# A change to a kernel

A Trainium2 kernel in raw Bass. Each change is traced through the code before it is run; then its result is given, and at the end why.

## The inputs

From the reference program:

~~~python
D_MODEL = 1024
BATCH = 1
SEQ = 256
DEPTH = 2
GRID_W = 64
CTX_LEN = 256
MLA_HEADS = 8
MLA_NOPE = 64
MLA_ROPE = 32
MLA_V = 64
MLA_Q_LORA = 256
MLA_KV_LORA = 128
MLA_SCALE = (MLA_NOPE + MLA_ROPE) ** -0.5
NA_HEADS = 4
NA_HEAD_DIM = 64
NA_WIN_R = 8
NA_WIN_C = 16
NA_COL_BLOCK = 16
NA_KEY_COLS = 32
NA_SCALE = NA_HEAD_DIM ** -0.5
FT_GROUPS = 4
FT_GROUP_DIM = 64
N_EXPERTS = 16
N_GROUPS = 4
EXPERTS_PER_GROUP = N_EXPERTS // N_GROUPS
TOP_K = 2
EXPERT_FF = 256
ROPE_THETA = 10000.0
NORM_EPS = 1e-6
Q_BLOCK = 128
NEG_INF = -1e30
N_BRANCH = 3
MLA_WIDTH = MLA_HEADS * MLA_V
NA_WIDTH = NA_HEADS * NA_HEAD_DIM
FT_WIDTH = FT_GROUPS * FT_GROUP_DIM
IN_SPLITS = (MLA_Q_LORA, MLA_KV_LORA, MLA_ROPE, NA_WIDTH, NA_WIDTH, NA_WIDTH, FT_WIDTH)
IN_WIDTH = sum(IN_SPLITS)
kernel_name = 'hybrid_mla_natten_fnet_groupmoe_block'
_drawn_inputs = setup_inputs
def setup_inputs(seed: int = 0) -> dict:
    key = jax.random.key(seed)
    ks = jax.random.split(key, 32)
    cnt = [0]
    def nrm(shape, scale):
        k = ks[cnt[0]]
        cnt[0] += 1
        return jax.random.normal(k, shape, jnp.float32) * scale
    D = D_MODEL
    L = DEPTH
    return {
        'x': nrm((BATCH, SEQ, D), 1.0),
        'c': nrm((BATCH, D), 1.0),
        'ctx': nrm((BATCH, CTX_LEN, D), 1.0),
        'c_ctx': nrm((D,), 1.0),
        'w_ada': nrm((L, D, 6 * D), 0.5 * D ** -0.5),
        'b_ada': nrm((L, 6 * D), 0.02),
        'norm1_g': 1.0 + nrm((L, D), 0.05),
        'norm2_g': 1.0 + nrm((L, D), 0.05),
        'w_in': nrm((L, D, IN_WIDTH), D ** -0.5),
        'q_norm_g': 1.0 + nrm((L, MLA_Q_LORA), 0.05),
        'w_q_up': nrm((L, MLA_Q_LORA, MLA_HEADS * (MLA_NOPE + MLA_ROPE)), MLA_Q_LORA ** -0.5),
        'kv_norm_g': 1.0 + nrm((L, MLA_KV_LORA), 0.05),
        'w_kv_up': nrm((L, MLA_KV_LORA, MLA_HEADS * (MLA_NOPE + MLA_V)), MLA_KV_LORA ** -0.5),
        'na_rpb': nrm((L, NA_HEADS, 2 * NA_WIN_R - 1, 2 * NA_WIN_C - 1), 0.1),
        'w_gate': nrm((L, D, N_BRANCH * D), D ** -0.5),
        'b_gate': nrm((L, N_BRANCH * D), 0.02),
        'w_br_mla': nrm((L, MLA_WIDTH, D), MLA_WIDTH ** -0.5),
        'w_br_na': nrm((L, NA_WIDTH, D), NA_WIDTH ** -0.5),
        'w_br_ft': nrm((L, FT_WIDTH, D), FT_WIDTH ** -0.5),
        'w_out': nrm((L, D, D), D ** -0.5),
        'router_w': nrm((D, N_EXPERTS), D ** -0.5),
        'router_bias': nrm((N_EXPERTS,), 0.01),
        'w_e_gate': nrm((L, N_EXPERTS, D, EXPERT_FF), D ** -0.5),
        'w_e_up': nrm((L, N_EXPERTS, D, EXPERT_FF), D ** -0.5),
        'w_e_down': nrm((L, N_EXPERTS, EXPERT_FF, D), EXPERT_FF ** -0.5),
        'final_norm_g': 1.0 + nrm((D,), 0.05),
    }
def setup_inputs(seed=0):
    import zlib
    import numpy as np
    out = dict(_drawn_inputs(seed))
    spreads = {}
    factors = {'q_norm_g': 6.754, 'kv_norm_g': 8.0, 'na_rpb': 8.0, 'b_gate': 5.925}
    for name, (base, spread) in spreads.items():
        noise = np.random.default_rng([zlib.crc32(name.encode()), seed]).standard_normal(out[name].shape)
        drawn = base * np.exp(spread * noise) if base else spread * noise
        out[name] = jnp.asarray(drawn.astype(out[name].dtype))
    for name, factor in factors.items():
        out[name] = (out[name] * factor).astype(out[name].dtype)
    return out
~~~

## The kernel

This version passes the check below. Parts that the changes do not touch are left out, as marked.

~~~python
from contextlib import ExitStack
import concourse.bass as bass
from concourse import mybir
import numpy as np
F32 = mybir.dt.float32
F32R = mybir.dt.float32r
ALU = mybir.AluOpType
ACT = mybir.ActivationFunctionType
AX = mybir.AxisListType.X
P = 128
D = 1024
KB = D // P
S_LAT = 256
S_CTX = 256
T = S_LAT + S_CTX
# ... lines 16 to 22 left out
N_EXP, N_GRP = 16, 4
PER_GRP = N_EXP // N_GRP
# ... lines 25 to 31 left out
CW = 256
# ... lines 33 to 35 left out
N_MERGE = D // CW
N_OUT = D // CW
# ... lines 38 to 41 left out
N_MIX = N_IN + N_UP + 4 * N_MERGE + N_OUT
V_BADA, V_N1, V_N2, V_BG, V_QG, V_KVG = 0, 48, 56, 64, 88, 90
V_LAYER = 91
V_C = DEPTH * V_LAYER
# ... lines 46 to 52 stand in the diff
        base = nc.sbuf_base + (-nc.sbuf_base) % 64
        at = [base]
        def place(name, shape, dt, off=None):
            size = 4 * int(np.prod(shape[1:]))
            o = at[0] if off is None else off
            if off is None:
                at[0] += size + (-size) % 32
            return nc.alloc_sbuf_tensor_at(name, shape, dt, offset=o)
# ... lines 61 to 64 left out
        xc = nc.alloc_sbuf_tensor_at("xc", [P, KB, T], F32, offset=h_at)
        xtok = nc.alloc_sbuf_tensor_at("xtok", [P, T // P, D], F32, offset=h_at + 4 * KB * T)
# ... lines 67 to 71 left out
        sq = place("sq", [P, 2, T], F32)
        rinv = place("rinv", [P, T], F32)
        vec = place("vec", [P, V_ALL], F32)
        ident = place("ident", [P, P], F32)
# ... lines 76 to 82 stand in the diff
        junk = place("junk", [P, 8], F32)
        of_stream = nc.alloc_sbuf_tensor_at("of_stream", [P, 8], F32R, offset=at[0] - 32)
        smx = place("smx", [P, 2, 8], F32)
        lower_of = place("lower_of", [P, 4, 4], F32)
        before = place("before", [P, P], F32)
# ... lines 88 to 91 left out
        A0 = at[0]
        K1 = 1024
# ... lines 94 to 111 left out
        fpq = [place("fpq", [P, 512], F32, A0 + 89 * K1), rinv]
# ... lines 113 to 119 left out
        htok_hi = place("htok_hi", [P, 4, D], F32R, A0)
        htok_lo = place("htok_lo", [P, 4, D], F32R, A0 + 16 * K1)
        y_hi = place("y_hi", [P, 4, D], F32R, A0)
        y_lo = place("y_lo", [P, 4, D], F32R, A0 + 16 * K1)
        yx_hi = nc.alloc_sbuf_tensor_at("yx_hi", [P, 3, D], F32R, offset=h_at)
        yx_lo = nc.alloc_sbuf_tensor_at("yx_lo", [P, 3, D], F32R, offset=h_at + 16 * K1)
# ... lines 126 to 129 left out
        rt = place("rt", [P, 14, 4, N_EXP], F32, R0)
        shw = place("shw", [P, 2, KB, N_EXP], F32, R0)
        pairs6 = place("pairs6", [P, 4, 4, 8], F32, R0 + 2 * 256)
# ... lines 133 to 147 stand in the diff
        gsl = place("gsl", [P, 7, 4], F32, S0 + 192)
        over = place("over", [P, 4, 3], F32, S0 + 320)
        ahead = place("ahead", [P, 4], F32, S0 + 384)
# ... lines 151 to 159 left out
        bank = [ctx.enter_context(nc.psum_tensor(f"bank{i}", [P, 512], F32)) for i in range(8)]
        def sem(name):
            return ctx.enter_context(nc.semaphore(name))
        full = [sem(f"bank_full{i}") for i in range(8)]
        free = [sem(f"bank_free{i}") for i in range(8)]
# ... lines 165 to 177 left out
        xc_done = sem("xc_done")
        z_done = sem("z_done")
        stream_done = sem("stream_done")
# ... lines 181 to 186 stand in the diff
        gxhi_done = sem("gxhi_done")
        spread_done = sem("spread_done")
        spread_used = sem("spread_used")
# ... lines 190 to 196 left out
        sum_done = sem("sum_done")
# ... lines 198 to 215 left out
        mlo_done = sem("mlo_done")
# ... lines 217 to 230 left out
        pick_done = sem("pick_done")
# ... lines 232 to 237 left out
        def results(n, banks=None, chunk=False):
            got = []
            for i in range(n):
                b = banks[i] if banks else turn[0] % 8
                if not banks:
                    turn[0] += 1
                got.append((b, held[b]))
                if chunk:
                    of_chunk[b].append(held[b])
                held[b] += 1
            return got
        def nth(b, was):
            return was + 1 - sum(n < was for n in of_chunk[b])
# ... lines 251 to 266 left out
        for l in range(DEPTH):
# ... lines 268 to 270 left out
            s["naq"] = results(2, chunk=True)
            s["qss"], s["kvss"] = results(1), results(1)
            s["nak"], s["navu"] = results(2, chunk=True), results(4, chunk=True)
            s["qup"], s["kup"], s["vup"], s["ftp"], s["fto"] = [], [], [], [], []
            for g in range(4):
                s["qup"] += results(1) + results(1, chunk=(g == 3))
                if g < n_ft:
                    s["ftp"] += results(1)
                if 1 <= g <= n_ft:
                    s["fto"] += results(1)
            s["kup"] += results(2)
            if n_ft == 4:
                s["fto"] += results(1)
            s["kup"] += results(1) + results(1, chunk=True)
            s["vup"] += results(3) + results(1, chunk=True)
            its = items(l)
            s["S"] = [results(2, [2 * (i % 2), 2 * (i % 2) + 1]) for i in range(len(its))]
            s["PT"] = [results(nk // 2, [4, 5]) for _, _, _, _, nk in its]
            s["O"] = [results(1, [6])[0] for i in range(len(its) // 2)]
# ... lines 290 to 294 left out
            for j in range(N_MERGE):
                gate, lead = results(6, chunk=True), results(2, chunk=True)
                c0, c1 = results(1, chunk=True) + results(1), results(2, chunk=True)
# ... lines 298 to 304 stand in the diff
            n_ext = nq // P - 1
            n_it = 4 * (4 + n_ext)
            s["n_ext"], s["n_it"] = n_ext, n_it
            s["warm"] = results(1, [1], chunk=True)
            s["rank"] = results(1, [0])
            s["ind"] = results(2, [0, 1]) if l == 0 else []
            s["gs"] = [results(1, [2 + kb % 6])[0] for kb in range(KB)]
            s["gsl"], s["row"] = results(1, [5]), results(1, [6])
            s["gu"] = [results(1, [i % 2], chunk=True)[0] for i in range(n_it)]
            s["hdT"] = [results(1, [2 + i % 2])[0] for i in range(n_it)]
            s["Y"] = [results(2, [4, 5], chunk=True) for u in range(4 + n_ext)]
            s["gx"] = [results(1, [6 + i % 2])[0] for i in range(KB)]
            s["back"] = [results(1, [6 + i % 2])[0] for i in range(KB - 2)]
            s["back"] += [results(1, [i % 2])[0] for i in range(2)]
            s["back"] += [results(1, [6 + i % 2])[0] for i in range(KB - 2)]
            plan.append(s)
        last_norm = results(2, chunk=True)
# ... lines 322 to 332 left out
        first = {}
# ... lines 334 to 405 left out
        def _(sp):
            sp.dma_start(vec[:], vecs).then_inc(vec_in, 16)
# ... lines 408 to 436 left out
        def _(pool):
            nc.gpsimd.memset(ident[:], 0.0).then_inc(consts, 1)
            nc.gpsimd.memset(ones[:], 1.0).then_inc(consts, 1)
# ... lines 440 to 442 left out
            nc.gpsimd.affine_select(out=ident[:], in_=ident[:], compare_op=ALU.not_equal, fill=1.0, base=0,
                                    pattern=[[-1, P]], channel_multiplier=1).then_inc(consts, 1)
            pool.wait_ge(consts, 4)
            nc.gpsimd.affine_select(out=before[:], in_=ones[:], compare_op=ALU.is_gt, fill=0.0, base=0,
# ... lines 447 to 451 left out
            nc.gpsimd.affine_select(out=lower_of[:], in_=ones[:, 0:16].rearrange("p (i j) -> p i j", j=4), compare_op=ALU.is_gt,
# ... lines 453 to 460 left out
            for l in range(DEPTH):
# ... lines 462 to 467 left out
                pool.dma_start(fd[:], dft[:, 1024:1280].rearrange("p (a n) -> p a n", a=2)).then_inc(cst_in[l], 16)
                pool.dma_start(nab[:], biases[l]).then_inc(nab_in[l], 16)
# ... lines 470 to 475 stand in the diff
        @block.scalar
        def _(act):
            n_sq = [0]
            n_norm = [0]
            def half_high(g):
# ... lines 481 to 485 left out
                nc.scalar.copy(w_hi[:, g % N_HI, :], raw[:, ring_slot[c], o:o + HALF]).then_inc(hi_done, 1)
# ... lines 487 to 491 left out
            def square(src):
# ... lines 493 to 495 left out
                nc.scalar.activation(sq[:, n % 2, 0:src.shape[-1]], src, ACT.Square).then_inc(sq_done, 1)
                n_sq[0] += 1
            def root(res, n, width):
                b, was = res
                act.wait_ge(full[b], nth(b, was))
                ins = nc.scalar.activation(rinv[:, 0:n], bank[b][:, 0:n], ACT.Sqrt, bias=eps[:, 0:1], scale=1.0 / width)
# ... lines 502 to 505 left out
            def norm_root(res, nt):
                act.wait_ge(sum_done, n_norm[0])
                nc.scalar.activation(rs[:, 0:nt // P], bank[res[0][0]][:, 0:nt // P], ACT.Sqrt, bias=eps[:, 0:1],
                                     scale=1.0 / D).then_inc(free[res[0][0]], 1)
            def block_square(kb, nt):
                if kb >= 2:
                    act.wait_ge(acc_done, acc_from(n_norm[0]) + max(kb - 2, 1))
                nc.scalar.activation(sq[:, kb % 2, 0:nt], x[:, kb, 0:nt], ACT.Square).then_inc(nsq_done, 1)
# ... lines 514 to 519 left out
            def mod_rows(g):
# ... lines 521 to 523 left out
                nc.scalar.copy(group_rows(g), bank[group_bank(g)][:]).then_inc(ada_rows, 1)
# ... lines 525 to 542 left out
            def token_block(l, kb, nt):
                b, was = plan[l]["tok"][kb]
                act.wait_ge(full[b], nth(b, was))
# ... lines 546 to 549 left out
            nc.scalar.activation(cs[:, 8:8 + KB * N_COND].rearrange("p (k n) -> p k n", n=N_COND)[:, :, 0:2],
                                 vec[:, V_C:V_C + 2 * KB].rearrange("p (k s) -> p k s", s=2), ACT.Silu).then_inc(cs_done, 1)
# ... lines 552 to 559 left out
            for l in range(DEPTH):
# ... lines 561 to 569 left out
                for i, (b, was) in enumerate(L["qlat"]):
                    nc.scalar.copy(lat[:, i, 0:nq], bank[b][:, 0:nq]).then_inc(lat_done, 1)
                    square(bank[b][:, 0:nq])
                    act.wait_ge(sq_done, n_sq[0])
                    act.sem_inc(free[b], 1)
                b, was = L["kvlat"][0]
                nc.scalar.copy(lat[:, 2, :], bank[b][:]).then_inc(lat_done, 1)
# ... lines 577 to 579 left out
                act.sem_inc(free[b], 1)
# ... lines 581 to 589 left out
                def lat_high(i):
                    n = nq if i < 2 else T
                    act.wait_ge(latn_done, 3 * l + i + 1)
                    nc.scalar.copy(lat_hi[:, i, 0:n], lat[:, i, 0:n]).then_inc(lathi_done, 1)
# ... lines 594 to 599 left out
                for i, (b, was) in enumerate(L["nak"]):
                    nc.scalar.copy(nak[:, i, :], bank[b][:]).then_inc(free[b], 1)
                high(s0 + 6)
                chunk_done(s0 + 5)
                for i in range(0, nq // P, 2):
                    b, was = L["navu"][i]
                    nc.scalar.copy(u[:, i, :], bank[b][:, CW:2 * CW]).then_inc(ua_done, 1)
                high(s0 + 7)
                for i in (0, 2):
                    b, was = L["navu"][i]
                    nc.scalar.copy(nav[:, i, :], bank[b][:, 0:CW]).then_inc(free[b], 1)
                def spectrum(g):
                    b, was = L["ftp"][g]
                    act.wait_ge(full[b], nth(b, was))
                    nc.scalar.copy(fpq[g % 2][:], bank[b][:]).then_inc(free[b], 1)
                def fourier_high(g):
                    b, was = L["fto"][g]
                    act.wait_ge(full[b], nth(b, was))
                    t0 = (g // 2) * S_LAT
                    nc.scalar.copy(o_sp[:, 6 + g % 2, 0, t0:t0 + S_LAT], bank[b][:, 0:S_LAT]).then_inc(ohi_done, 1)
                def keys(i):
                    b, was = L["kup"][i]
                    act.wait_ge(full[b], nth(b, was))
                    nc.scalar.copy(k[0:64, 2 * i, :], bank[b][0:64, :])
                    nc.scalar.copy(k[0:64, 2 * i + 1, :], bank[b][64:128, :]).then_inc(free[b], 1)
# ... lines 625 to 634 left out
                for i in (0, 2):
                    b, was = L["vup"][i]
                    act.wait_ge(full[b], nth(b, was))
                    nc.scalar.copy(v[:, i, :], bank[b][:]).then_inc(free[b], 1)
# ... lines 639 to 649 left out
                def turned(i):
                    for half, (b, was) in enumerate(L["PT"][i]):
                        act.wait_ge(full[b], nth(b, was))
                        nc.scalar.copy(probT[:, i % 2, 2 * half:2 * half + 2, :], bank[b][:].rearrange("p (k q) -> p k q", k=2))\
                          .then_inc(free[b], 1)
                def out_high(i):
                    kind, h, q0, k0, nk = its[i]
                    b, was = L["O"][i // 2]
                    act.wait_ge(full[b], nth(b, was))
                    ob = h // 2 + (0 if kind == "mla" else 4)
                    nc.scalar.copy(o_sp[:, ob, 0, q0:q0 + S_LAT], bank[b][:, 0:S_LAT]).then_inc(ohi_done, 1)
# ... lines 661 to 680 left out
                for j in range(N_MERGE):
                    M = L["merge"][j]
                    for a in range(3):
# ... lines 684 to 686 left out
                        for c in range(2):
                            b, was = M["gate"][2 * a + c]
                            if j > 0:
                                act.wait_ge(mlo_done, 2 * (N_MERGE * l + j))
                            col = lay + V_BG + 8 * a + 2 * j + c
                            nc.scalar.activation(g3[:, a, c, 0:nq], bank[b][:, 0:nq], ACT.Sigmoid,
                                                 bias=vec[:, col:col + 1]).then_inc(free[b], 1)
                    for c in range(2):
                        half_high(2 * s + 4 + c)
                        act.wait_ge(m_done, 2 * (N_MERGE * l + j) + c + 1)
                        nc.scalar.copy(m_hi[:, 2 * j + c, 0:nq], g3[:, 0, c, 0:nq]).then_inc(mhi_done, 1)
# ... lines 698 to 700 left out
                for j in range(N_OUT):
                    if j > 0:
                        block_squares(L["out"][j - 1], (2 * j - 2, 2 * j - 1), nq)
                    half_high(2 * s + 4)
                    if j > 0:
                        token_block(l, 2 * j - 2, nt)
# ... lines 707 to 718 stand in the diff
                preload(ACT.Sigmoid)
                act.wait_ge(z_done, l + 1)
                nc.scalar.activation(rt[:, 0, 0:nt, :], rt[:, 1, 0:nt, :], ACT.Sigmoid).then_inc(sc_done, 1)
# ... lines 722 to 729 left out
                half_high(2 * s + 5)
                n_it, n_ext = L["n_it"], L["n_ext"]
# ... lines 732 to 738 stand in the diff
                    return nc.scalar.activation(to[:, kb, 0:n], bank[b][:, 0:n], ACT.Identity, bias=mod[:, l, 24 + kb, 0:1])
                if ns == 2:
                    slot_rows(0, 0, 512)
                for kb in range(KB):
                    b, was = L["gs"][kb]
                    act.wait_ge(full[b], nth(b, was))
# ... lines 745 to 750 left out
                def extra_high(kb):
                    b, was = L["gx"][kb]
                    act.wait_ge(full[b], nth(b, was))
# ... lines 754 to 758 left out
                def hidden_high(i):
                    b, was = L["hdT"][i]
                    act.wait_ge(full[b], nth(b, was))
                    nc.scalar.copy(hdT_hi[:, i % 2, :], bank[b][:, 0:FF]).then_inc(hdhi_done, 1)
                def rows_high(u):
                    chunk_done(down_chunk(l, 4 * u + 3))
                    to = y_hi[:, u, :] if u < 4 else yx_hi[:, u - 4, :]
                    for c in range(2):
                        b, was = L["Y"][u][c]
                        nc.scalar.copy(to[:, c * 512:(c + 1) * 512], bank[b][:]).then_inc(yhi_done, 1)
                for i in range(n_it + 1):
# ... lines 770 to 791 left out
                    if i == 0:
                        b, was = L["row"][0]
                        act.wait_ge(full[b], nth(b, was))
                        nc.scalar.copy(sbr[:, 0:nq], bank[b][:, 0:nq]).then_inc(free[b], 1)
# ... lines 796 to 802 left out
        def _(dve):
            n_link = [0]
            def link(ins):
                n_link[0] += 1
                ins.then_inc(chain, 1)
                dve.wait_ge(chain, n_link[0])
# ... lines 809 to 819 left out
            def gather_square(n, kb, nt):
# ... lines 821 to 823 left out
                nc.vector.tensor_tensor(rinv[:, 0:nt], sq[:, 0, 0:nt] if kb == 1 else rinv[:, 0:nt], sq[:, kb % 2, 0:nt],
                                        ALU.add).then_inc(acc_done, 1)
# ... lines 826 to 834 left out
            def norm(l, nt):
# ... lines 836 to 883 left out
                dve.sem_inc(free[b], 1)
            def modulated(g):
                dve.wait_ge(ada_turned, g + 1)
                b = group_bank(g)
                if g < n_early:
                    for a, (l, c) in enumerate(pairs[g]):
                        o = l * V_LAYER + V_BADA + 2 * c
                        ins = nc.vector.tensor_tensor(mod[:, l, 2 * c:2 * c + 2, :],
                                                      bank[b][:, 4 * a:4 * a + 4].rearrange("p (m s) -> p m s", s=2),
                                                      vec[:, o:o + 2].rearrange("p (m o) -> p m o", o=1)
                                                      .to_broadcast([P, 2, 2]), ALU.add)
                else:
# ... lines 896 to 898 left out
                    for r in range(n):
                        ins = nc.vector.tensor_tensor(
                            mod[:, l, 2 * c + 4 * r:2 * c + 4 * r + 4, :],
                            bank[b][:, 0:8 * n].rearrange("p (a w) -> p a w", w=2 * n)[:, :, 2 * r:2 * r + 2],
                            vec[:, o + 4 * r:o + 4 * r + 4].rearrange("p (a o) -> p a o", o=1).to_broadcast([P, 4, 2]), ALU.add)
                ins.then_inc(ada_mod, 1)
            def coefficients(l, which, k0, k1):
                o = l * V_LAYER + V_N1 + 8 * which
                dve.wait_ge(ada_mod, k1 // 2 if (l, which) == (0, 0) else ada_upto[0 if which == 0 else l])
                link(nc.vector.scalar_tensor_tensor(
                    out=coef[:, l, which, k0:k1, :], in0=mod[:, l, 24 * which + 8 + k0:24 * which + 8 + k1, :], scalar=1.0,
# ... lines 910 to 918 stand in the diff
                gather_square(0, kb, T)
            norm(0, T)
            for l in range(DEPTH):
                nq = T if l == 0 else S_LAT
                L = plan[l]
                s0 = first["in", l]
# ... lines 925 to 932 left out
                link(nc.vector.tensor_tensor(tmp[0:64, 1, :], bank[b][64:128, :], rp[64:128, 1, :], ALU.mult))
                dve.sem_inc(free[b], 1)
                nc.vector.tensor_tensor(k[64:128, 0, :], tmp[0:64, 0, :], tmp[0:64, 1, :], ALU.add)\
# ... lines 936 to 939 left out
                link(nc.vector.reciprocal(rinv[:, 0:nq], rinv[:, 0:nq]))
                dve.wait_ge(lat_done, 3 * l + 3)
                for i in range(2):
                    nc.vector.scalar_tensor_tensor(out=lat[:, i, 0:nq], in0=lat[:, i, 0:nq],
                                                   scalar=vec[:, lay + V_QG + i:lay + V_QG + i + 1],
                                                   in1=rinv[:, 0:nq], op0=ALU.mult, op1=ALU.mult)\
# ... lines 946 to 955 left out
                nc.vector.scalar_tensor_tensor(out=lat[:, 2, :], in0=lat[:, 2, :],
                                               scalar=vec[:, lay + V_KVG:lay + V_KVG + 1],
                                               in1=rinv[:], op0=ALU.mult, op1=ALU.mult).then_inc(latn_done, 1)
# ... lines 959 to 972 left out
                def query(h):
                    b, was = L["qup"][h]
                    if h < HEADS - 1:
                        dve.wait_ge(full[b], nth(b, was))
# ... lines 977 to 987 left out
                def keys(i):
                    b, was = L["kup"][i]
                    if i == 1:
                        dve.wait_ge(full[b], nth(b, was))
# ... lines 992 to 1005 left out
                dve.wait_ge(full[b], nth(b, was))
# ... lines 1007 to 1013 left out
                def maxima(i):
# ... lines 1015 to 1018 left out
                    for qb in range(2):
                        b, was = L["S"][i][qb]
                        dve.wait_ge(full[b], nth(b, was))
# ... lines 1022 to 1067 left out
                for j in range(N_MERGE):
# ... lines 1069 to 1085 left out
                    def merged_low(c):
                        dve.wait_ge(mhi_done, 2 * (N_MERGE * l + j) + c + 1)
                        nc.vector.tensor_tensor(m_lo[:, 2 * j + c, 0:nq], g3[:, 0, c, 0:nq],
                                                m_hi[:, 2 * j + c, 0:nq].bitcast(F32), ALU.subtract)\
                          .then_inc(mlo_done, 1)
# ... lines 1091 to 1095 left out
                    dve.wait_ge(full[b], nth(b, was))
# ... lines 1097 to 1116 left out
                nc.vector.tensor_reduce(shift[:], shw[:].rearrange("p s k e -> p s e k"), AX, ALU.add).then_inc(shw_done, 1)
                n_norm = 2 * l + 1
                for j in range(N_OUT):
# ... lines 1120 to 1125 left out
                    for c in range(2):
                        b, was = L["out"][j][c]
                        if c == 0:
                            dve.wait_ge(full[b], nth(b, was))
                        else:
                            chunk_done(s)
                        for st in range(ns):
                            t = slice(st * S_LAT, (st + 1) * S_LAT)
                            ins = nc.vector.scalar_tensor_tensor(
                                out=x[:, 2 * j + c, t], in0=bank[b][:, t], scalar=mod[:, l, 16 + 2 * j + c, st:st + 1],
                                in1=x[:, 2 * j + c, t], op0=ALU.mult, op1=ALU.add)
                        ins.then_inc(free[b], 1)
                        dve.wait_ge(free[b], was + 1)
                        for st in range(ns):
                            t = slice(st * S_LAT, (st + 1) * S_LAT)
                            ins = nc.vector.tensor_scalar(xc[:, 2 * j + c, t], x[:, 2 * j + c, t],
                                                          coef[:, l, 1, 2 * j + c, st:st + 1], None, ALU.mult)
                        ins.then_inc(xc_done, 1)
                    if j == 1:
                        b, was = L["shift"]
                        dve.wait_ge(full[b], nth(b, was))
                        nc.vector.tensor_copy(shift[:], bank[b][:, 0:2 * N_EXP].rearrange("p (s e) -> p s e", e=N_EXP))\
                          .then_inc(free[b], 1)
                    s += 1
                dve.sem_inc(x_done, 1)
                n_it, n_ext = L["n_it"], L["n_ext"]
                def R(i):
                    return rt[:, i, 0:nt, :]
# ... lines 1154 to 1159 left out
                def tt(o, a, b_, op):
                    link(nc.vector.tensor_tensor(o, a, b_, op))
                def total(o, i):
# ... lines 1163 to 1170 stand in the diff
                nc.vector.tensor_tensor(by_stream, by_stream, shift[:, 0:ns, :].rearrange("p s (o e) -> p s o e", o=1)
                                        .to_broadcast([P, ns, nt // ns, N_EXP]), ALU.add).then_inc(z_done, 1)
                dve.wait_ge(sc_done, l + 1)
                tt(R(1), R(0), over_t(vec[:, V_RB:V_RB + N_EXP]), ALU.add)
                sel, pr = G(R(1)), pairs6[:, 0:nt]
                nc.vector.tensor_tensor(pr[:, :, :, 0:3], sel[:, :, :, 0:3], sel[:, :, :, 1:4], ALU.add)
                nc.vector.tensor_tensor(pr[:, :, :, 3:5], sel[:, :, :, 0:2], sel[:, :, :, 2:4], ALU.add)
                tt(pr[:, :, :, 5:6], sel[:, :, :, 0:1], sel[:, :, :, 3:4], ALU.add)
                link(nc.vector.tensor_reduce(H(6, 0, 4), pr[:, :, :, 0:6], AX, ALU.max))
                def beaten(o, v):
# ... lines 1181 to 1183 left out
                    tt(wins[:, 0:nt, :, 4:8], vj, vi, ALU.is_equal)
                    tt(wins[:, 0:nt, :, 4:8], wins[:, 0:nt, :, 4:8],
# ... lines 1186 to 1193 left out
                link(nc.vector.memset(cum[:, 0:4], 0.0))
                for t in range(nt):
                    ins = nc.vector.tensor_tensor(cum[:, 4 * t + 4:4 * t + 8], cum[:, 4 * t:4 * t + 4], gm[:, t, :], ALU.add)
# ... lines 1197 to 1204 left out
                dve.wait_ge(full[b], nth(b, was))
# ... lines 1206 to 1217 left out
                nc.vector.tensor_tensor(H(12, 0, 4), H(12, 0, 4), rank, ALU.add).then_inc(free[b], 1)
                dve.wait_ge(free[b], was + 1)
                tt(H(12, 0, 4), H(12, 0, 4), gm, ALU.mult)
                nc.vector.tensor_reduce(slot[:, 0:nt], H(12, 0, 4), AX, ALU.add).then_inc(slot_done, 1)
# ... lines 1222 to 1276 left out
                def unit_gates():
                    b, was = L["gsl"][0]
                    dve.wait_ge(full[b], nth(b, was))
# ... lines 1280 to 1312 left out
                def onto_x(m, b, was):
                    dve.wait_ge(full[b], nth(b, was))
# ... lines 1315 to 1359 left out
                dve.sem_inc(x_done, 1)
                dve.sem_inc(moe_end, 1)
# ... lines 1362 to 1369 left out
        def _(pe):
            n_sq = [0]
            def claim(res):
                b, was = res
                if was:
                    pe.wait_ge(free[b], was)
# ... lines 1376 to 1379 left out
            def sums(res, n_blocks, nt):
# ... lines 1381 to 1389 left out
                pe.sem_inc(full[b], 1)
            def norm_sum(res, n, nt):
# ... lines 1392 to 1402 left out
                ins.then_inc(sum_done, 1)
# ... lines 1404 to 1462 left out
            pe.wait_ge(pick_done, 1)
# ... lines 1464 to 1471 left out
            for l in range(DEPTH):
# ... lines 1473 to 1655 left out
                for j in range(N_MERGE):
# ... lines 1657 to 1662 left out
                    for half in range(2):
                        pe.wait_ge(lo_done, 2 * s + half + 1)
                        for c in range(2):
                            for a, (k0, k1) in (((0, (0, 4)),), ((1, (4, 6)), (2, (6, 8))))[half]:
                                b, was = M["br"][c][a]
                                claim((b, was))
# ... lines 1669 to 1676 left out
                nt, n_it, n_ext = nq // P, L["n_it"], L["n_ext"]
                n_unit, ns = 4 + n_ext, nq // S_LAT
                bs, wass = L["norm2"][0]
# ... lines 1680 to 1696 stand in the diff
                    claim((b, was))
                    pe.wait_ge(sh2_done, l + 1)
                    for kb in range(4):
                        ins = nc.tensor.matmul(bank[b][0:4, kb * P:(kb + 1) * P], sh2[:, 4 * a + kb, :].bitcast(F32), ident[:],
                                               start=True, stop=True)
                    ins.then_inc(full[b], 1)
                for j in range(N_OUT):
                    for res in L["out"][j]:
                        claim(res)
                    for a in range(2):
                        pe.wait_ge(lo_done, 2 * s + a + 1)
                        for c, (b, was) in enumerate(L["out"][j]):
                            for kb in range(4 * a, 4 * a + 4):
                                pe.wait_ge(mlo_done, 8 * l + kb + 1)
# ... lines 1711 to 1716 left out
                        if a == 0 and j == 1:
                            b, was = L["shift"]
                            claim((b, was))
                            pe.wait_ge(shw_done, l + 1)
                            nc.tensor.matmul(bank[b][:, 0:2 * N_EXP], ones[:], shift[:].rearrange("p s e -> p (s e)"),
                                             start=True, stop=True).then_inc(full[b], 1)
# ... lines 1723 to 1743 stand in the diff
                def filler(n):
                    for _ in range(n):
                        nc.tensor.matmul(bank[bw][:, 0:256], ident[:], xc[:, 0, 0:256], start=True, stop=True)
# ... lines 1747 to 1752 left out
                claim((b, was))
                pe.wait_ge(tables, 1)
                pe.wait_ge(cum_done, l + 1)
                nc.tensor.matmul(bank[b][:, 0:4 * nt + 4], ones[:],
                                 rt[:, 13, 0:4, :].rearrange("p t e -> p (t e)")[:, 0:4 * nt + 4], start=True, stop=True)
                nc.tensor.matmul(bank[b][:, 0:4 * nt], before[:], rt[:, 7, 0:nt, 0:4], start=False, stop=True,
                                 skip_group_check=True).then_inc(full[b], 1)
# ... lines 1760 to 1762 left out
                pe.sem_inc(free[bw], 1)
                t0 = 0 if l == 0 else 4
                def slot_rows(a, c0, c1):
                    b, was = L["ind"][a]
                    claim((b, was))
# ... lines 1768 to 1771 left out
                    for t in range(nt):
                        o = 2 + t // 2
                        ins = nc.tensor.matmul(bank[b][0:4, 0:c1 - c0], of_stream[:, o:o + 4], perm[:, t, c0:c1],
                                               start=(t == 0), stop=(t == nt - 1))
                    ins.then_inc(full[b], 1)
                def gather(res, h, kb, c0, c1, start):
                    b, was = res
                    for t in range(nt):
                        pe.wait_ge(htok_done if h is htok_hi else htlo_done, t0 + t + 1)
                        if start and c0 == 0:
                            pe.wait_ge(perm_done, t0 + t + 1)
                        last = ns == 1 and not start and t == nt - 1
                        ins = nc.tensor.matmul(bank[b][:, 0:c1 - c0], h[:, t, kb * P:(kb + 1) * P], perm[:, t, c0:c1],
# ... lines 1785 to 1787 left out
                def shifted(res, kb, c0, c1):
                    if ns == 1:
                        return
                    b, was = res
                    bi, wasi = L["ind"][c0 // 512]
# ... lines 1793 to 1799 stand in the diff
                    gather(L["gs"][kb], htok_hi, kb, 0, 512, True)
                def gathered_low(kb):
                    gather(L["gs"][kb], htok_lo, kb, 0, 512, False)
# ... lines 1803 to 1814 left out
                def up(i, a):
# ... lines 1816 to 1818 left out
                    if a == 0:
                        claim((b, was))
# ... lines 1821 to 1937 left out
def _chunks(i):
    got = [_over_width(i["w_ada"][l]) for l in range(DEPTH)]
    for l in range(DEPTH):
# ... lines 1941 to 1947 left out
        got.append(_over_rows(w[:, n1:n2]))
        qu = i["w_q_up"][l].reshape(2, P, HEADS, NOPE + ROPE)
        qu = np.concatenate([qu, qu[..., NOPE:][..., swap]], 3).reshape(2, P, -1)
        got.append(qu.transpose(1, 0, 2).reshape(1, P, CH))
        kv = i["w_kv_up"][l].reshape(KV_LORA, HEADS, NOPE + VD)
        rest = np.zeros((P, HALF - HEADS * NOPE), np.float32)
        kv = np.concatenate([kv[..., :NOPE].reshape(P, -1), rest, kv[..., NOPE:].reshape(P, -1), rest], 1)
        got.append(kv.reshape(1, P, CH))
        gate = _over_width(i["w_gate"][l]).reshape(3, N_MERGE, P, CH)
        br = _over_width(np.concatenate([i["w_br_mla"][l], i["w_br_na"][l], i["w_br_ft"][l]], 0))
        for j in range(N_MERGE):
            got += [gate[:, j], br[j:j + 1]]
        got.append(_over_width(i["w_out"][l]))
        for e in range(N_EXP):
            up = np.concatenate([i["w_e_gate"][l, e], i["w_e_up"][l, e]], 1)
            got.append(up.reshape(2, 4, P, 2 * FF).transpose(0, 2, 1, 3).reshape(2, P, CH))
            got.append(i["w_e_down"][l, e].reshape(2, P, D).transpose(1, 0, 2).reshape(1, P, CH))
# ... lines 1965 to 1967 left out
def _vectors(i):
    cols = []
    for l in range(DEPTH):
        cols += [_columns(i[n][l]) for n in ("b_ada", "norm1_g", "norm2_g", "b_gate", "q_norm_g", "kv_norm_g")]
    cols.append(np.stack([_columns(i["c"][0]), _columns(i["c_ctx"])], 2).reshape(P, 2 * KB))
    cols.append(_columns(i["final_norm_g"]))
# ... lines 1974 to 1979 stand in the diff
    inv = 10000.0 ** (-np.arange(n, dtype=np.float32) / n)
    t = np.arange(S_LAT)
    ang = np.concatenate([(t // GRID_W)[:, None] * inv, (t % GRID_W)[:, None] * inv], 1).astype(np.float32).T
    cos = np.concatenate([np.concatenate([np.cos(ang)] * 2, 0), np.ones((ROPE, S_CTX))], 1)
    sin = np.concatenate([np.concatenate([-np.sin(ang), np.sin(ang)], 0), np.zeros((ROPE, S_CTX))], 1)
    by_head = np.concatenate([np.ones((NOPE, T)), cos, sin], 0) * MLA_SCALE
    return np.stack([by_head, np.concatenate([cos, cos, sin, sin], 0)], 1).astype(np.float32)
def _dft_tables():
# ... lines 1988 to 1995 left out
    return np.concatenate([tok] + feat, 1).astype(np.float32)
# ... lines 1997 to 2006 left out
    full = np.where(seen, rpb[:, :, dr, dc], np.float32(NEG))
# ... lines 2008 to 2027 left out
~~~

## The check

Each version is built for the chip and then run in the instruction-level simulator with its race detector on. The run must end, and the outputs must be finite and agree with the reference within bounds. A version can fail by a data race, a semaphore race, a deadlock, NaN or inf, wrong values, a read of memory that it has not written, or a refusal by the build. The simulator fills memory that was never written with NaN and refuses most reads of bytes that still belong to an earlier tile.

## Change 1, to the kernel above

~~~diff
--- before.py
+++ after.py
@@ -46,7 +46,7 @@
 V_FN = V_C + 2 * KB
 V_RB = V_FN + KB
 V_RW = V_RB + N_EXP + 2
-V_ALL = V_RW + KB * N_EXP
+V_ALL = V_RW + KB * N_EXP + 16
 def build(nc, wts, xin, vecs, rope, dft, biases, out):
     ctx = ExitStack()
     with ctx:
@@ -76,7 +76,7 @@
         ones = place("ones", [P, P], F32)
         eps = place("eps", [P, 8], F32)
         cs = place("cs", [P, 8 + KB * N_COND], F32)
-        pick = place("pick", [P, 8], F32)
+        pick = place("pick", [P, N_EXP], F32)
         mod = place("mod", [P, DEPTH, MOD, 2], F32)
         coef = place("coef", [P, DEPTH, 2, KB, 2], F32)
         rs = place("rs", [P, T // P], F32)
@@ -133,15 +133,17 @@
         wins = place("wins", [P, 4, 4, 8], F32, R0 + 4 * 256)
         shift = place("shift", [P, 2, N_EXP], F32, R0 + 14 * 256)
         sh2 = place("sh2", [P, KB, 4], F32R, R0 + 15 * 256)
-        sh4 = place("sh4", [4, D], F32R, A0 + 74 * K1)
+        sh4 = place("sh4", [P, D], F32R, A0 + 74 * K1)
         sbr = place("sbr", [P, T], F32, A0 + 78 * K1)
         s_act = place("s_act", [P, 2, FF], F32, A0 + 80 * K1)
+        lrow = place("lrow", [P, T], F32, A0 + 80 * K1)
         hid = place("hid", [P, 2, FF], F32, A0 + 82 * K1)
         diag = place("diag", [P, 4, P], F32, A0 + 82 * K1)
         hdT_hi = place("hdT_hi", [P, 2, FF], F32R, A0 + 84 * K1)
         hdT_lo = place("hdT_lo", [P, 2, FF], F32R, A0 + 86 * K1)
         slots = place("slots", [P, 7 * P], F32, A0 + 88 * K1)
         in_slot = place("in_slot", [4, 7 * P], F32R, A0 + 88 * K1)
+        in_slot0 = place("in_slot0", [P, 512], F32R, A0 + 78 * K1)
         S0 = A0 + 88 * K1 + 3584
         g4 = place("g4", [P, 4, 4], F32, S0)
         g48 = place("g48", [P, 4, 8], F32R, S0 + 64)
@@ -181,6 +183,8 @@
         rs_done = sem("rs_done")
         shw_done = sem("shw_done")
         sh2_done = sem("sh2_done")
+        sh4_clear = sem("sh4_clear")
+        lrow_done = sem("lrow_done")
         cum_done = sem("cum_done")
         permx_done = sem("permx_done")
         gshi_done = sem("gshi_done")
@@ -298,7 +302,8 @@
                 s["merge"].append({"gate": gate, "br": [[lead[0]] + c0, [lead[1]] + c1]})
             s["shift"] = results(1, [6])[0]
             s["sh4"] = results(2, [6, 6]) if l == 0 else []
-            s["norm2"] = results(1, [7], chunk=True)
+            s["norm2"] = results(1, [6], chunk=True)
+            s["lrow"], s["logit"] = results(1, [7]), results(1, [7])
             s["out"] = [results(1, [2 * (j % 2)]) + results(1, [2 * (j % 2) + 1], chunk=True) for j in range(N_OUT)]
             s["tok"] = [results(1, [4 + kb % 2])[0] for kb in range(KB)]
             nq = T if l == 0 else S_LAT
@@ -470,6 +475,10 @@
                 pool.wait_ge(krope_done, l + 1)
                 nc.gpsimd.tensor_copy(k[64:128, 1:HEADS, :], k[64:128, 0:1, :].to_broadcast([64, HEADS - 1, T]))\
                   .then_inc(kcopy_done, 1)
+                if l == 0:
+                    pool.wait_ge(mlo_done, 2 * N_MERGE)
+                    nc.gpsimd.memset(sh4[:].bitcast(F32), 0.0)
+                    nc.gpsimd.memset(in_slot0[:].bitcast(F32), 0.0).then_inc(sh4_clear, 1)
                 pool.wait_ge(x_done, 2 * l + 1)
                 nc.gpsimd.iota(slots[:], pattern=[[1, 7 * P]], base=0, channel_multiplier=0,
                                allow_small_or_imprecise_dtypes=True).then_inc(slots_in, 1)
@@ -707,12 +716,19 @@
                         token_block(l, 2 * j - 1, nt)
                     if ns == 2 and j >= 2:
                         b, was = L["sh4"][j - 2]
+                        act.wait_ge(sh4_clear, 1)
                         act.wait_ge(full[b], nth(b, was))
-                        nc.scalar.copy(sh4[:, (j - 2) * 512:(j - 1) * 512], bank[b][0:4, :]).then_inc(free[b], 1)
+                        nc.scalar.copy(sh4[0:4, (j - 2) * 512:(j - 1) * 512], bank[b][0:4, :]).then_inc(free[b], 1)
                     if j < N_OUT - 1:
                         half_high(2 * s + 5)
                         s += 1
                 block_squares(L["out"][N_OUT - 1], (KB - 2, KB - 1), nq)
+                b, was = L["lrow"][0]
+                act.wait_ge(full[b], nth(b, was))
+                act.wait_ge(mlo_done, 2 * N_MERGE * (l + 1))
+                nc.scalar.copy(lrow[:, 0:nq], bank[b][:, 0:nq]).then_inc(lrow_done, 1)
+                act.wait_ge(lrow_done, l + 1)
+                act.sem_inc(free[b], 1)
                 act.wait_ge(sum_done, n_norm[0])
                 nc.scalar.activation(rs[:, 0:nt], bank[L["norm2"][0][0]][:, 0:nt], ACT.Sqrt, bias=eps[:, 0:1],
                                      scale=1.0 / D).then_inc(rs_done, 1)
@@ -732,7 +748,7 @@
                 def slot_rows(a, c0, c1):
                     b, was = L["ind"][a]
                     act.wait_ge(full[b], nth(b, was))
-                    nc.scalar.copy(in_slot[:, c0:c1], bank[b][0:4, 0:c1 - c0]).then_inc(free[b], 1)
+                    nc.scalar.copy(in_slot0[0:4, :] if a == 0 else in_slot[:, c0:c1], bank[b][0:4, 0:c1 - c0]).then_inc(free[b], 1)
                 def shifted(to, kb, b, n):
                     if ns == 2:
                         return nc.scalar.copy(to[:, kb, 0:n], bank[b][:, 0:n])
@@ -910,9 +926,9 @@
                     in1=vec[:, o + k0:o + k1].rearrange("p (k s) -> p k s", s=1).to_broadcast([P, k1 - k0, 2]),
                     op0=ALU.add, op1=ALU.mult))
             dve.wait_ge(consts, 4)
-            link(nc.vector.tensor_tensor(pick[:], ident[:, 0:8], ident[:, 32:40], ALU.add))
-            link(nc.vector.tensor_tensor(pick[:], pick[:], ident[:, 64:72], ALU.add))
-            nc.vector.tensor_tensor(pick[:], pick[:], ident[:, 96:104], ALU.add).then_inc(pick_done, 1)
+            link(nc.vector.tensor_tensor(pick[:], ident[:, 0:N_EXP], ident[:, 32:32 + N_EXP], ALU.add))
+            link(nc.vector.tensor_tensor(pick[:], pick[:], ident[:, 64:64 + N_EXP], ALU.add))
+            nc.vector.tensor_tensor(pick[:], pick[:], ident[:, 96:96 + N_EXP], ALU.add).then_inc(pick_done, 1)
             nc.vector.tensor_copy(of_stream[:, 2:7:2], ones[:, 0:3])
             nc.vector.tensor_scalar(of_stream[:, 3:6:2], ones[:, 0:2], 0.0, None, ALU.mult).then_inc(stream_done, 1)
             for kb in range(1, KB):
@@ -1163,8 +1179,10 @@
                     link(nc.vector.tensor_reduce(o, i, AX, ALU.add))
                 dve.wait_ge(rs_done, l + 1)
                 link(nc.vector.reciprocal(rs[:, 0:nt], rs[:, 0:nt]))
-                b, was = L["norm2"][0]
-                tt(R(1), bank[b][:, 16:16 + nt * N_EXP].rearrange("p (t e) -> p t e", e=N_EXP),
+                dve.sem_inc(free[L["norm2"][0][0]], 1)
+                b, was = L["logit"][0]
+                dve.wait_ge(full[b], nth(b, was))
+                tt(R(1), bank[b][:, 0:nt * N_EXP].rearrange("p (t e) -> p t e", e=N_EXP),
                    rs[:, 0:nt].rearrange("p (t o) -> p t o", o=1).to_broadcast([P, nt, N_EXP]), ALU.mult)
                 dve.sem_inc(free[b], 1)
                 by_stream = R(1).rearrange("p (s t) e -> p s t e", s=ns)
@@ -1680,17 +1698,29 @@
                 def token_block(kb):
                     b, was = L["tok"][kb]
                     claim((b, was))
-                    if kb == 0:
-                        claim((bs, wass))
                     pe.wait_ge(xc_done, KB * l + kb + 1)
                     for t in range(nt):
-                        ins = nc.tensor.matmul(bank[bs][:, 16 + t * N_EXP:16 + (t + 1) * N_EXP], xc[:, kb, t * P:(t + 1) * P],
-                                               vec[:, V_RW + kb * N_EXP:V_RW + (kb + 1) * N_EXP], start=(kb == 0 and t == 0),
-                                               stop=(kb == KB - 1 and t == nt - 1), skip_group_check=True)
-                    if kb == KB - 1:
-                        ins.then_inc(sum_done, 1)
+                        ins = nc.tensor.transpose(bank[b][:, t * P:(t + 1) * P], xc[:, kb, t * P:(t + 1) * P], ident[:])
+                    ins.then_inc(full[b], 1)
+                def logit_rows(a):
+                    b, was = L["lrow"][0]
+                    if a == 0:
+                        claim((b, was))
+                    pe.wait_ge(xc_done, KB * l + 4 * a + 4)
+                    for g in range(4):
+                        kb = 4 * a + g
+                        w = V_RW + kb * N_EXP
+                        ins = nc.tensor.matmul(bank[b][32 * g:32 * g + 32, 0:nq], vec[:, w:w + 32], xc[:, kb, 0:nq],
+                                               start=(a == 0), stop=(a == 1), skip_group_check=True)
+                    if a == 1:
+                        ins.then_inc(full[b], 1)
+                def logits_by_token():
+                    b, was = L["logit"][0]
+                    claim((b, was))
+                    pe.wait_ge(lrow_done, l + 1)
                     for t in range(nt):
-                        ins = nc.tensor.transpose(bank[b][:, t * P:(t + 1) * P], xc[:, kb, t * P:(t + 1) * P], ident[:])
+                        ins = nc.tensor.matmul(bank[b][:, t * N_EXP:(t + 1) * N_EXP], lrow[:, t * P:(t + 1) * P], pick[:],
+                                               start=True, stop=True)
                     ins.then_inc(full[b], 1)
                 def shift_rows(a):
                     b, was = L["sh4"][a]
@@ -1723,21 +1753,27 @@
                         if a == 0 and j > 0:
                             token_block(2 * j - 2)
                             token_block(2 * j - 1)
+                            if j == 2:
+                                logit_rows(0)
                             if ns == 2 and j >= 2:
                                 shift_rows(j - 2)
                     s += 1
-                def sums_of(part):
+                def sums_of(part, first=False):
                     for t in range(nt):
-                        nc.tensor.matmul(bank[bs][:, t:t + 1], part[:, t * P:(t + 1) * P], ones[:, 0:1], start=False,
-                                         stop=False, skip_group_check=True)
+                        ins = nc.tensor.matmul(bank[bs][:, t:t + 1], part[:, t * P:(t + 1) * P], ones[:, 0:1],
+                                               start=(first and t == 0), stop=False, skip_group_check=True)
+                    return ins
                 n = 2 * l + 1
+                claim((bs, wass))
                 pe.wait_ge(acc_done, acc_from(n + 1))
-                sums_of(rinv)
+                sums_of(rinv, True)
                 pe.wait_ge(nsq_done, KB * n + KB - 1)
                 sums_of(sq[:, 0, :])
                 token_block(KB - 2)
+                logit_rows(1)
                 pe.wait_ge(nsq_done, KB * n + KB)
-                sums_of(sq[:, 1, :])
+                sums_of(sq[:, 1, :]).then_inc(sum_done, 1)
+                logits_by_token()
                 token_block(KB - 1)
                 bw, wasw = L["warm"][0]
                 claim((bw, wasw))
@@ -1793,7 +1829,8 @@
                     pe.wait_ge(free[bi], wasi + 1)
                     for bh, wash in L["sh4"]:
                         pe.wait_ge(free[bh], wash + 1)
-                    nc.tensor.matmul(bank[b][:, 0:c1 - c0], sh4[:, kb * P:(kb + 1) * P], in_slot[:, c0:c1],
+                    rows_, of_slot = (sh4[:], in_slot0[:]) if c0 == 0 else (sh4[0:4, :], in_slot[:, c0:c1])
+                    nc.tensor.matmul(bank[b][:, 0:c1 - c0], rows_[:, kb * P:(kb + 1) * P], of_slot,
                                      start=False, stop=True).then_inc(full[b], 1)
                 def gathered_high(kb):
                     claim(L["gs"][kb])
@@ -1974,6 +2011,7 @@
     cols.append(np.tile(i["router_bias"][None], (P, 1)))
     cols.append(np.zeros((P, 2), np.float32))
     cols.append(i["router_w"].reshape(KB, P, N_EXP).transpose(1, 0, 2).reshape(P, -1))
+    cols.append(np.zeros((P, 16), np.float32))
     return np.concatenate(cols, 1)
 def _rope_table():
     n = ROPE // 4
~~~

### Trace

1. The diff in order.
   - `V_ALL` grows by 16 columns. `pick` goes from 8 to 16 columns.
   - `sh4` goes from 4 to 128 partitions. New `lrow` at A0+80K and `in_slot0` at A0+78K.
   - New semaphores `sh4_clear` and `lrow_done`.
   - `norm2` moves from bank 7 to 6; new `lrow` and `logit` results on bank 7.
   - Pool clears `sh4` and `in_slot0` in layer 0.
   - ScalarE waits for the clear, copies `lrow`, and writes `in_slot0[0:4]`.
   - VectorE builds the wider `pick`, frees bank 6 early, and reads logits from bank 7 column 0.
   - TensorE gains `logit_rows` and `logits_by_token`, a `first` flag in `sums_of`, and 128-row operands in `shifted`.
   - `_vectors` appends 16 zero columns.

2. `vec`: the last slice is w = V_RW+7*16, read through w+32 = V_RW+144. `V_ALL` is V_RW+128+16, so it ends exactly there. The appended zeros follow `router_w` and the DMA fills all of `vec`. Growth is 64 B here and 32 B in `pick`. `of_stream` still lies on `junk`.

3. Do the logits come out right? For a=0, g=0..3 use kb=0..3; a=1 uses kb=4..7. Each matmul has K=128, M=32 and N=512 (256 in layer 1), at output partitions 32g. Rows 32g..32g+15 hold that kb's logits and rows 32g+16..31 hold products with the next kb's weights. `pick` column e is one at rows e, 32+e, 64+e, 96+e with e<16, so the second halves are dropped. `lrow[:, tP:(t+1)P]` as stationary gives [tokens, 16]: the sum of four groups over both halves, hence all eight kb. VectorE reads `0:nt*N_EXP`, which matches the written columns.

4. Written bits in bank 7: does one quadrant's `start` clear another's sums? The Trainium skill's PSUM page says a first matmul clears the bank only in the quadrants it writes. The four outputs occupy four quadrants, so a=1 adds to its own a=0 result. In `logits_by_token` each t has start=True; that clears bits, not data, and nothing accumulates afterwards. All 128 rows are written before ScalarE copies them.

5. Bank 6 sums: the removed logits carried the `norm2` result's only `start`, then in bank 7. Now `sums_of(rinv, True)` starts at t=0; t=1..3 find clear bits and overwrite their columns; the two `sq` passes add. `sum_done` comes from the last matmul of the third pass, so all columns have landed. No matmul has stop=True here, but the group check is skipped and that flag has no observable effect.

6. Bank 6 counts in layer 0: if shift has was=w, the two `sh4` results have w+1 and w+2, and `norm2` w+3. `claim((bs, wass))` waits free[6] >= w+3, reached when ScalarE frees the second `sh4` at its j=3. TensorE issued `shift_rows(1)` earlier, so no cycle forms. `norm2` is freed by VectorE after `rs_done`, when the Sqrt read is over. It stays a chunk result, so full[6] counting is unchanged.

7. Bank 7 counts: `lrow` claims at j=2, where xc_done 8l+4 is already needed by `token_block(3)`. ScalarE waits full[7], copies, waits `lrow_done` l+1, then frees. `logit` claims that free and also waits `lrow_done`; VectorE frees it after a linked read. Every increment is ordered behind the previous one.

8. Does the tail deadlock? TensorE: sums, nsq_done KB*n+7, sums, `token_block(6)`, `logit_rows(1)` on xc_done 8l+8, nsq_done KB*n+8, sums, then `lrow_done`. ScalarE: `token_block(4)` and `(5)`, second `sh4`, squares 6 and 7, then full[7]. Squares need VectorE's accumulations, not the logits. Bank 4 for kb=6 needs ScalarE's kb=4 copy, earlier in its stream. Each wait is met by something earlier.

9. `lrow` takes 2048 B at A0+80K, ending where `diag` and `hid` start. Does `s_act` overwrite it while TensorE reads? ScalarE first passes `z_done`, which follows the logit bank's full. Its write waits mlo_done 8(l+1) and full[7], which needs the last xc, hence all output projections. Earlier merge data there is finished.

10. `sh4` and `in_slot0` clear: Pool waits mlo_done 8, all of layer 0's `merged_low`. The addresses of `m_hi`, `m_lo` and `g3` are left out; `m_hi` and `m_lo` are still read by the output projection, so whether 78K..80K holds them is not printed. `sh4` at 74K was already written at that time, and the chosen wait matches `g3` lying here. Only the second memset increments `sh4_clear`; each Q7 core takes instructions in its own order, so completion of the second on all eight covers the first.

11. Do all 128 rows have data? ScalarE waits `sh4_clear` 1 before `sh4[0:4]`; its `in_slot0[0:4]` copy is later in the same stream. TensorE's `shifted` waits free[bi] and free[bh] from those copies, so it sees zeros in rows 4..127. The products add zero. The clear precedes Pool's x_done wait in a stream that already waited for later events, so nothing blocks.

12. `sbr` shares 78K with `in_slot0`. ScalarE writes `sbr` inside the i loop, after waiting full of all eight `gs` results; in layer 0 that full is the increment on `shifted` itself. Extras with c0 >= 512 use `in_slot`, whose bytes at 512 and above are still written by slot_rows. Slice widths are 512 against 512.

13. Operands: the clears write F32R storage through `bitcast(F32)`, then F32R matmuls read it. `of_stream` made its zeros through a VectorE multiply into F32R instead, which leaves a builder check on rounded producers as a question. Zero is exact in either format, and the Trainium skill does not say that such a producer is refused. `pick` users outside the diff are left out; their first eight columns keep their values.

14. The forecast is a pass. The riskiest new access is TensorE's 128-row read of `in_slot0`; `pe.wait_ge(free[bi], wasi + 1)` behind `act.wait_ge(sh4_clear, 1)` closes it. What remains is a build refusal over the F32 memset and the unprinted merge addresses.

Verdict before the run: it passes the check (chance of passing: 66 in 100).

### Result

The version passed the check. It also gave the right result on a Trainium2 chip.

## Why change 1 passed

A near version read memory that it had not written, or went out of bounds:

~~~text
RuntimeError: Attempt to read data for sbuf tensor in_slot_126 (id: 83) accessed memory that's potentially conflicting with
  - slots_125 (line 60, 
~~~

From that version to this one:

~~~diff
--- before.py
+++ after.py
@@ -143,5 +143,6 @@
         hdT_lo = place("hdT_lo", [P, 2, FF], F32R, A0 + 86 * K1)
         slots = place("slots", [P, 7 * P], F32, A0 + 88 * K1)
-        in_slot = place("in_slot", [P, 7 * P], F32R, A0 + 88 * K1)
+        in_slot = place("in_slot", [4, 7 * P], F32R, A0 + 88 * K1)
+        in_slot0 = place("in_slot0", [P, 512], F32R, A0 + 78 * K1)
         S0 = A0 + 88 * K1 + 3584
         g4 = place("g4", [P, 4, 4], F32, S0)
@@ -477,5 +478,6 @@
                 if l == 0:
                     pool.wait_ge(mlo_done, 2 * N_MERGE)
-                    nc.gpsimd.memset(sh4[:].bitcast(F32), 0.0).then_inc(sh4_clear, 1)
+                    nc.gpsimd.memset(sh4[:].bitcast(F32), 0.0)
+                    nc.gpsimd.memset(in_slot0[:].bitcast(F32), 0.0).then_inc(sh4_clear, 1)
                 pool.wait_ge(x_done, 2 * l + 1)
                 nc.gpsimd.iota(slots[:], pattern=[[1, 7 * P]], base=0, channel_multiplier=0,
@@ -747,5 +749,5 @@
                     b, was = L["ind"][a]
                     act.wait_ge(full[b], nth(b, was))
-                    nc.scalar.copy(in_slot[0:4, c0:c1], bank[b][0:4, 0:c1 - c0]).then_inc(free[b], 1)
+                    nc.scalar.copy(in_slot0[0:4, :] if a == 0 else in_slot[:, c0:c1], bank[b][0:4, 0:c1 - c0]).then_inc(free[b], 1)
                 def shifted(to, kb, b, n):
                     if ns == 2:
@@ -1828,5 +1830,6 @@
                     for bh, wash in L["sh4"]:
                         pe.wait_ge(free[bh], wash + 1)
-                    nc.tensor.matmul(bank[b][:, 0:c1 - c0], sh4[:, kb * P:(kb + 1) * P], in_slot[:, c0:c1],
+                    rows_, of_slot = (sh4[:], in_slot0[:]) if c0 == 0 else (sh4[0:4, :], in_slot[:, c0:c1])
+                    nc.tensor.matmul(bank[b][:, 0:c1 - c0], rows_[:, kb * P:(kb + 1) * P], of_slot,
                                      start=False, stop=True).then_inc(full[b], 1)
                 def gathered_high(kb):
~~~

The pass holds because every byte of the new 128-row operand has a writer under its own name before TensorE reads it. `shifted` now contracts over `sh4[:]` and `in_slot0[:]` when `c0 == 0`, though ScalarE writes only rows 0 to 3 of each. Rows 4 to 127 come from Pool's two memsets. ScalarE passes `act.wait_ge(sh4_clear, 1)` before writing `sh4[0:4, ...]` and, later in its stream, `in_slot0[0:4, :]`; TensorE then waits on `free[bi]` and `free[bh]`, which those copies raise.

The near version read `in_slot[:, c0:c1]` with 128 partitions at `A0 + 88 * K1`, the bytes of `slots`. It cleared only `sh4`, and `in_slot[0:4, c0:c1]` was the only write of `in_slot` in the lines shown. Rows 4 to 127 still held Pool's iota under `slots`. The message names both tensors; the reading instruction is not shown and is likely this matmul.

The rule comes from the stated check: most reads of bytes that still belong to an earlier tile are refused, here even where `sh4`'s zero rows would cancel finite values. What the near version does on a chip is not run. Here `in_slot0` is cleared under its own name on all 128 rows at `A0 + 78 * K1`, bytes that `sbr` takes over only later, and extras read only four rows.

The trace in hindsight. Step 11 decided it, following the clear through ScalarE to TensorE. One phrase is false and one is loose. Step 10: "`sh4` at 74K was already written at that time": the old first write came in the output loop at j = 2, after `shift_rows(0)`; the clear needs only `mlo_done` 8, so it can be earlier. Step 11: "a stream that already waited for later events" holds of the `x_done` wait, which stood there before the change and follows the clear; apart from the clear's own `mlo_done` wait, the wait printed just before the clear is `krope_done`, an earlier event. Steps 10 and 12 lean on left-out lines: the merge buffers' addresses, with `g3` a guess, and the calls of `shifted`. The result settles that the build accepts the F32 memsets, and that the simulator's run met no conflict with the merge buffers; the chip's result was also right.

To carry over. When a matmul operand is widened from a few partitions to all 128, check that each added row is written under that tensor's own name before the read, above all where the tensor overlays another, even if the other operand is zero there.
